# Two token-mixing branches, gated merge, output projection and gated feed-forward layer

A Trainium2 kernel in raw Bass, and a series of changes to it. Each change is traced through the code, then its result is given.

Each engine runs its own instruction block, and counting semaphores are the only order between engines. The sync queue loads weight units into `RAW` = 4 raw buffers. The scalar engine rounds each unit to a high part, a subtraction leaves the low part, and the tensor engine forms three products per unit in eight PSUM banks. The merge puts gates in banks 0 and 1 and branch results in banks 2 to 5, and then the output projection fills two banks for each of four token blocks. Every block is normalised, added to `resid`, transposed back into PSUM and split into `h_hi` and `h_lo`, which feed an eleven-trip FFN loop, whose results feed a down projection.

## The inputs

The reference program's inputs, by name, type and shape:

~~~text
x: float32 [1, 512, 1024]
meta_tokens: float32 [16, 1024]
norm_mix_pre: float32 [1, 1024]
norm_mix_post: float32 [1, 1024]
w_in: float32 [1, 1024, 5376]
rw_shift_mu: float32 [1, 1792]
rw_decay_up: float32 [1, 64, 512]
rw_decay_base: float32 [1, 512]
rw_aaa_up: float32 [1, 64, 512]
rw_aaa_base: float32 [1, 512]
rw_gate_up: float32 [1, 128, 512]
rw_k_k: float32 [1, 512]
rw_k_a: float32 [1, 512]
rw_r_k: float32 [1, 8, 64]
rw_ln_gain: float32 [1, 512]
rw_ln_bias: float32 [1, 512]
w_branch_sb: float32 [1, 512, 1024]
w_branch_rw: float32 [1, 512, 1024]
w_out: float32 [1, 1024, 1024]
norm_ffn_pre: float32 [1, 1024]
norm_ffn_post: float32 [1, 1024]
w_ffn_gate: float32 [1, 1024, 2816]
w_ffn_up: float32 [1, 1024, 2816]
w_ffn_down: float32 [1, 2816, 1024]
~~~

## The kernel

This version passes the check below. Parts that the changes do not touch are left out, as marked.

~~~python
from contextlib import ExitStack
import concourse.bass as bass
from concourse import mybir
F32 = mybir.dt.float32
F32R = mybir.dt.float32r
U8 = mybir.dt.uint8
ALU = mybir.AluOpType
ACT = mybir.ActivationFunctionType
P = 128
D = 1024
SEQ = 512
META = 16
T = META + SEQ
HALF = T // 2
KT = D // P
HD = 64
PAIRS = 4
C = 64
PAD = C - META
NC_ = 1 + SEQ // C
TP = NC_ * C
LEVELS = 6
DFF = 2816
FT = DFF // P
QB = SEQ // P
RMS_EPS = 1e-6
GN_EPS = 64e-5
DEC = 0.6065306597126334
BIG_Z = 40.0
N_ZERO = 3
HIDDEN = -1e30
SQ, SK, SV, RR, RK, RV, XWA, XG, GSB, GRW = 0, 4, 8, 12, 16, 20, 24, 25, 26, 34
V_MU, V_DB, V_AB, V_KK, V_KA, V_RK, V_LG, V_LB = 0, 14, 18, 22, 26, 30, 34, 38
NVEC = 42
K_ID, K_TRI, K_CTRI, K_BLK, K_LT, K_LE, K_IST, K_RST = 0, 128, 256, 384, 512, 576, 640, 704
NK = K_RST + T
NB = LEVELS * C
RAW = 4
SPL = 2
BLOCKS = (4, 0, 1, 2, 3)
ORDER = [("xwa", XWA, 0), ("xg", XG, 0)]
# ... lines 42 to 44 left out
N_IN = len(ORDER)
AHEAD = 3
MERGE = []
# ... lines 48 to 52 left out
U_MIX = N_IN
U_OUT = U_MIX + 3 * KT
U_FFN = U_OUT + KT
U_DOWN = U_FFN + 2 * FT
N_UNITS = U_DOWN + FT
N_FFN_LOOP = 2 * FT // RAW
assert U_FFN % SPL == 0 and 2 * FT % RAW == 0 and RAW % SPL == 0
PREP_PE = ["decay", "aaa", "norm"]
PREP_ACT = ["sig", "ksq", "aaa", "inc", "inv", "exc", "rnorm"]
PREP_DVE = ["csum", "max", "recip", "kkn", "a", "bneg", "b", "k_a", "kmod", "rk"]
PREP_POOL = ["csum_x", "kk", "chunk", "r", "k"]
INV_ITEMS = {"A": (["A"], [], ["aab", "xt0", "arb"], ["ixt"]),
# ... lines 65 to 67 left out
SEQ_ITEMS = {"B": ([], [], [], ["bh"]),
# ... lines 69 to 74 left out
ATT_ITEMS = {**{f"Q{_j}": ([f"Q{_j}"], [f"z{_j}"], [], [f"m{_j}"] if _j < 4 else []) for _j in range(5)},
             "M": ([], [], ["min1", "min0"], []),
             "E1": ([], ["exp1"], [], []), "E0": ([], ["exp0"], [], []),
             "L1": ([], ["ln1"], ["max1"], []), "L0": ([], ["ln0"], ["max0"], []),
             "H1": ([], [], ["hi1", "lo1"], []), "H0": ([], [], ["hi0", "lo0"], []),
             **{f"C{_j}": ([f"C{_j}"], [], [f"s{_j}"], []) for _j in range(5)},
             "V1": ([], ["w1"], [], []), "V0": ([], ["w0", "wm"], [], []),
             "O": (["O"], ["o"], [], [])}
ITEMS = {"inv": INV_ITEMS, "seq": SEQ_ITEMS, "att": ATT_ITEMS}
POST_ITEMS = {"mean": (["mean0", "mean1"], ["sq0", "sq1"], ["centre0", "centre1"], []),
              "var": (["var0", "var1"], ["root0", "root1"], ["recip0", "recip1"], []),
              "gate": (["gate0", "gate1"], ["gain0", "gain1"], ["norm0", "norm1"], ["bonus0", "bonus1"]),
              "out": ([], ["hi0", "hi1"], ["out0", "out1"], ["lo0", "lo1"])}
LATE = [("osb", 0), ("mean", 0), ("unit", 0), ("unit", 1), ("var", 0), ("mean", 1), ("unit", 2), ("gate", 0),
        ("out", 0), ("unit", 3), ("var", 1), ("unit", 4), ("gate", 1), ("out", 1), ("unit", 5)]
LATE += [("unit", i) for i in range(2 * AHEAD, len(MERGE))]
POST_PE, POST_ACT, POST_DVE, POST_POOL = (
    [("post", r, step) for item, r in LATE if item in POST_ITEMS for step in POST_ITEMS[item][e]] for e in range(4))
OUT_ORDER = (3, 0, 1, 2)
DOWN_ORDER = (2, 3, 0, 1)
HELD = 6
U_HELD = N_UNITS - HELD
def tail_steps(lists):
    return [f"{s}{t - i}" for t in range(QB + len(lists) - 1) for i, steps in enumerate(lists)
            if 0 <= t - i < QB for s in steps]
TAIL_1_ACT = ["sq0", "root0", "sq1", "root1", "sq_f0", "root_f0", "sq_f1", "root_f1",
              "sq2", "root2", "sq_f2", "root_f2", "sq3", "root3", "sq_f3", "root_f3"]
TAIL_1 = ["rec0", "z0", "res0", "rec1", "z1", "res1", "rec_f0", "xn0", "rec_f1", "xn1",
          "rec2", "z2", "res2", "rec_f2", "xn2", "rec3", "z3", "res3", "rec_f3", "xn3"]
TAIL_FFN = ["silu", "act", "hi", "lo"]
TAIL_2_ACT = tail_steps([["sq_a", "sq_b", "root"]])
TAIL_2 = tail_steps([["gain_a", "mean_a", "gain_b", "rec", "res_a", "res_b"]])
FFN_AT = len(TAIL_1)
LAST_AT = FFN_AT + FT * len(TAIL_FFN)
def after(steps, n, step):
    return n * len(steps) + steps.index(step) + 1
def mixing_order():
# ... lines 112 to 142 left out
MIXING = mixing_order()
LAST_C = NC_ - 1
LEFT_OUT = [("seq", LAST_C, s) for s in ("T0", "T1", "S", "bh", "kh", "decay", "s")]
MIX_PE, MIX_ACT, MIX_DVE, MIX_POOL = (
    [(kind, n, step) for kind, n, item in MIXING for step in ITEMS[kind][item][e] if (kind, n, step) not in LEFT_OUT]
    for e in range(4))
def upto(steps, kind, n, step):
    return steps.index((kind, n, step)) + 1
def build(nc, x, meta, w_in, w_sb, w_rw, w_out, w_g, w_u, w_d, decay_up, aaa_up, gate_up,
          vecs, g_mix_pre, g_mix_post, g_ffn_pre, g_ffn_post, kf, kb, out):
    with ExitStack() as ctx:
        def sem(name):
            return ctx.enter_context(nc.semaphore(name))
# ... lines 156 to 158 left out
        def sb(name, shape, dt=F32):
            size = 1
            for n in shape[1:]:
                size *= n
            size *= 1 if dt == U8 else 4
            t = nc.alloc_sbuf_tensor_at(name, shape, dt, offset=cursor[0])
            cursor[0] += (size + 31) // 32 * 32
            assert cursor[0] <= end, (name, cursor[0], end)
            return t
# ... lines 168 to 234 left out
        def st(name):
            return sb(name, [P, PAIRS, C])
# ... lines 237 to 243 left out
        NS = 1280 + SEQ
# ... lines 245 to 267 left out
        def at(offset, name, shape, dt=F32):
            cursor[0] = offset
            return sb(name, shape, dt)
# ... lines 271 to 285 left out
        psum = ctx.enter_context(nc.psum_tensor("psum", [P, 8, 512], F32))
        def bank(b, n=512):
            return psum[:, b, 0:n]
        def both(b):
            return psum[:, b:b + 2, 0:HALF]
        def halves(ap):
            return ap.rearrange("p (a b) -> p a b", a=2)
        def quads(b, n):
            return psum[:, b, 0:PAIRS * n].rearrange("p (q n) -> p q n", q=PAIRS)
# ... lines 295 to 341 left out
        def tile_of(w, f):
            return w[:, f * P:(f + 1) * P].rearrange("(k p) n -> p k n", p=P)
        def raw3(u, k=KT):
            return raw[u % RAW][:, 0:k * P].rearrange("p (k n) -> p k n", k=k)
        def load_unit(sp, u):
            if u >= RAW:
                sp.wait_ge(w_split, u - RAW + 1)
            if u < U_MIX:
                sp.dma_start(raw3(u), tile_of(w_in, ORDER[u][1])).then_inc(w_in_raw[u % RAW], 16)
            elif u < U_OUT:
                kind, j = MERGE[u - U_MIX]
                if kind == "branch":
                    half = KT // 2
                    sp.dma_start(raw3(u)[:, 0:half], tile_of(w_sb, j)).then_inc(w_in_raw[u % RAW], 16)
                    sp.dma_start(raw3(u)[:, half:KT], tile_of(w_rw, j)).then_inc(w_in_raw[u % RAW], 16)
                else:
                    f = (GSB if kind == "gate_sb" else GRW) + j
                    sp.dma_start(raw3(u), tile_of(w_in, f)).then_inc(w_in_raw[u % RAW], 16)
            elif u < U_FFN:
                k = u - U_OUT
                sp.dma_start(raw[u % RAW][:], w_out[k * P:(k + 1) * P, :]).then_inc(w_in_raw[u % RAW], 16)
            else:
                k = u - U_DOWN
                sp.dma_start(raw[u % RAW][:], w_d[k * P:(k + 1) * P, :]).then_inc(w_in_raw[u % RAW], 16)
        def split(u):
            if U_OUT + SPL <= u < U_FFN:
                return o_hi[u - U_OUT - SPL], o_lo[u - U_OUT - SPL]
            if U_HELD <= u < N_UNITS - SPL:
                return held_hi[u - U_HELD], held_lo[u - U_HELD]
            return w_hi[u % SPL], w_lo[u % SPL]
        def landed(u):
            n = sum(1 + (U_MIX <= v < U_OUT and MERGE[v - U_MIX][0] == "branch")
                    for v in range(u % RAW, u + 1, RAW))
            return 16 * n
        def hi_unit(act, u):
            act.wait_ge(w_in_raw[u % RAW], landed(u))
            if SPL <= u < U_OUT + SPL or U_FFN + SPL <= u < U_HELD:
                act.wait_ge(w_used, u - SPL + 1)
            elif U_FFN <= u < U_FFN + SPL:
                act.wait_ge(w_used, u - KT + 1)
            elif u >= N_UNITS - SPL:
                act.wait_ge(w_used, u - HELD + 1)
            nc.scalar.activation(split(u)[0][:], raw[u % RAW][:], ACT.Copy).then_inc(w_hi_done, 1)
        def lo_unit(dve, u):
            dve.wait_ge(w_hi_done, u + 1)
            hi, lo = split(u)
            nc.vector.tensor_sub(lo[:], raw[u % RAW][:], hi[:].bitcast(F32)).then_inc(w_split, 1)
        def products(u, w0, outs, xh, xl, kts, last=False):
            hi, lo = w_hi[u % SPL], w_lo[u % SPL]
            n = 0
            total = 3 * len(kts)
            for i, k in enumerate(kts):
                for w, xs in ((hi, xh), (hi, xl), (lo, xh)):
                    for o, (c0, c1) in outs:
                        mm = nc.tensor.matmul(o, w[:, (w0 + i) * P:(w0 + i + 1) * P], xs[:, k, c0:c1],
                                              start=(n == 0), stop=(n == total - 1))
                    n += 1
            return mm
        WIDTH = [SEQ - P * j for j in range(QB)] + [SEQ]
        OFF = [sum(WIDTH[:j]) for j in range(QB + 1)]
        KEYS = [(META + P * j, P) for j in range(QB)] + [(0, META)]
        PART = (slice(0, NS // 2), slice(NS // 2, NS))
        I0, I1 = (0, 2), (1, 3)
        S0, S1 = 4, 5
        CBANK, QBANK = 6, 7
        def cols(c):
            return slice(c * C, (c + 1) * C)
        def head(h):
            return slice(h * C, (h + 1) * C)
        def y_of(p):
            return ar[:, 0, p, C:TP]
        @block.sync
        def _(sp):
            sp.dma_start(xb[4][0:META, :], meta).then_inc(x_in[4], 16)
            sp.dma_start(xb[0][:], x[0:P, :]).then_inc(x_in[0], 16)
            sp.dma_start(g_row[:], g_mix_pre.to_broadcast([P, D])).then_inc(gain_in, 16)
            sp.dma_start(ident, kf[:, K_ID:K_ID + P]).then_inc(ident_in, 16)
            for b in range(1, QB):
                sp.dma_start(xb[b][:], x[b * P:(b + 1) * P, :]).then_inc(x_in[b], 16)
            load_unit(sp, 0)
            sp.dma_start(vrow[:], vecs).then_inc(vec_in, 16)
            load_unit(sp, 1)
            for dst, src in ((masks_f[:], kb), (consts[:, K_TRI:NK], kf[:, K_TRI:NK]), (lora[0:64, :], decay_up),
                             (lora[64:P, :], aaa_up), (gup[:], gate_up)):
                sp.dma_start(dst, src).then_inc(const_in, 16)
            for u in range(2, U_FFN):
                load_unit(sp, u)
                if u == U_FFN - 3:
                    sp.wait_ge(w_used, U_OUT)
                    sp.wait_ge(mrg_dve, 4 * KT)
                    for i, g in enumerate((g_mix_post, g_ffn_pre, g_ffn_post)):
                        sp.dma_start(grows[:, i, :], g.to_broadcast([P, D])).then_inc(rows_in, 16)
                    for b in OUT_ORDER:
                        sp.dma_start(resid[:, b, :], x[b * P:(b + 1) * P, :]).then_inc(resid_in, 16)
            with sp.Fori(0, N_FFN_LOOP) as i:
                for s in range(RAW):
                    sp.wait_ge(w_split, i * RAW + (U_FFN + s - RAW + 1))
                    f = i * (RAW // 2) + s // 2
                    w = (w_g, w_u)[s % 2]
                    sl = (U_FFN + s) % RAW
                    sp.dma_start(raw[sl][:, :].rearrange("p (k n) -> p k n", k=KT),
                                 w.rearrange("(k p) n -> p k n", p=P)[:, :, bass.ds(f * P, P)]
                                 ).then_inc(w_in_raw[sl], 16)
            for u in range(U_DOWN, N_UNITS):
                load_unit(sp, u)
            for n, b in enumerate(DOWN_ORDER):
                for h, part in enumerate("ab"):
                    sp.wait_ge(tail_dve, LAST_AT + TAIL_2.index(f"res_{part}{n}") + 1)
                    sp.dma_start(out[b * P:(b + 1) * P, 512 * h:512 * h + 512],
                                 resid[:, b, 512 * h:512 * h + 512]).then_inc(stored, 16)
            sp.wait_ge(stored, 32 * QB)
        @block.gpsimd
        def _(pool):
            g = nc.gpsimd
            def lo_beside(us):
                for u in us:
                    pool.wait_ge(w_hi_done, u + 1)
                    g.tensor_sub(w_lo[u % SPL][:], raw[u % RAW][:], w_hi[u % SPL][:].bitcast(F32)).then_inc(w_split, 1)
            lo_beside([0])
            pool.wait_ge(const_in, 16 * 5)
# ... lines 462 to 527 left out
        def gate_no(i):
            kind, j = MERGE[i]
            return 2 * j + (kind == "gate_rw")
        def norm_cols(b):
            return (0, META) if b == 4 else (META + P * b, P)
        @block.scalar
        def _(act):
            s_ = nc.scalar
            def norm_hi(n, width, c0, b=None):
                b = n % 4 if b is None else b
                for h in range(2):
                    act.wait_ge(n_tp, n + h + 1)
                    s_.activation(h_hi[:, 4 * h:4 * h + 4, c0:c0 + width], quads(b + h, width),
                                  ACT.Copy).then_inc(n_hi, 1)
            def square(i):
                b = BLOCKS[i]
                n = META if b == 4 else P
                act.wait_ge(x_in[b], 16)
                s_.activation(xn[b][0:n, :], xb[b][0:n, :], ACT.Square,
                              accum_out=small[0:n, b:b + 1]).then_inc(n_sq, 1)
            def root(i):
                b = BLOCKS[i]
                act.wait_ge(n_dve, 2 * i + 3)
                s_.activation(small[:, 24 + b:25 + b], small[:, 16 + b:17 + b], ACT.Sqrt).then_inc(n_rs, 1)
# ... lines 552 to 673 left out
            for kind, i in LATE:
# ... lines 675 to 680 left out
                if kind == "mean":
                    for q in range(2):
                        act.wait_ge(post_dve, upto(POST_DVE, "post", i, f"centre{q}"))
                        if i:
                            act.wait_ge(post_pe, upto(POST_PE, "post", i - 1, f"var{q}"))
                        s_.activation(ysq[q][:], y_of(2 * i + q), ACT.Square).then_inc(post_act, 1)
                if kind == "var":
                    for q in range(2):
# ... lines 689 to 703 left out
                if kind == "unit":
                    u = U_MIX + i
                    what, j = MERGE[i]
                    act.wait_ge(w_used, u + 1)
                    if what == "branch":
                        hi_unit(act, u + 2)
                        act.wait_ge(mrg_dve, 4 * j + 3)
                        s_.activation(mg_hi[:, j, :], mrg_t[0][:], ACT.Copy).then_inc(mrg_hi, 1)
                    else:
                        n = gate_no(i)
                        if j >= AHEAD:
                            act.wait_ge(mrg_dve, 4 * (j - AHEAD) + 2)
                        s_.activation(sig_t[n % (2 * AHEAD)][:], bank(n % 2), ACT.Sigmoid).then_inc(gate_out, 1)
                        hi_unit(act, u + 2)
            for k in range(KT - 2):
                hi_unit(act, U_OUT + k + 2)
            def tail_root(block, count):
                act.wait_ge(tail_act, count)
                s_.activation(small[:, 16 + block:17 + block], small[:, block:block + 1], ACT.Sqrt,
                              bias=small[:, 6:7], scale=1.0 / D).then_inc(tail_act, 1)
            def tail_square(block, t, count):
                if t < QB - 1:
                    act.wait_ge(blocks_done, t + 1)
                else:
                    act.wait_ge(w_used, U_FFN)
                s_.activation(ztok[block][:], psum[:, 2 * block:2 * block + 2, :], ACT.Square,
                              accum_out=small[:, block:block + 1]).then_inc(tail_act, 1)
                tail_root(block, count)
            act.wait_ge(eps_ok, 1)
            def out_square(n):
                tail_square(OUT_ORDER[n], n, TAIL_1_ACT.index(f"sq{n}") + 1)
            def ffn_square(n):
                b = OUT_ORDER[n]
                act.wait_ge(tail_dve, TAIL_1.index(f"res{n}") + 1)
                s_.activation(ztok[b][:], resid[:, b, :], ACT.Square,
                              accum_out=small[:, b:b + 1]).then_inc(tail_act, 1)
                tail_root(b, TAIL_1_ACT.index(f"sq_f{n}") + 1)
            def out_hi(n):
                norm_hi(10 + 2 * n, P, P * OUT_ORDER[n], 2 * OUT_ORDER[n])
            out_square(0)
            out_square(1)
            ffn_square(0)
            ffn_square(1)
            out_square(2)
            out_hi(0)
            out_hi(1)
            ffn_square(2)
            hi_unit(act, U_FFN)
            hi_unit(act, U_FFN + 1)
            out_square(3)
            out_hi(2)
            ffn_square(3)
            out_hi(3)
            with act.Fori(0, N_FFN_LOOP) as i:
                for s in range(RAW):
                    u0 = U_FFN + s
                    act.wait_ge(w_used, i * RAW + (u0 + 1))
                    if s % 2 == 0:
                        t = s // 2
                        act.wait_ge(tail_dve, i * (2 * len(TAIL_FFN)) + (FFN_AT + (t - 2) * len(TAIL_FFN) + 1))
                        s_.activation(ffn_t[t][:], bank(2 * t), ACT.Sigmoid).then_inc(f_sig, 1)
                    v = u0 + 2
                    act.wait_ge(w_in_raw[v % RAW], i * 16 + landed(v))
# ... lines 767 to 769 left out
            for t, b in enumerate(DOWN_ORDER):
# ... lines 771 to 774 left out
                act.wait_ge(tail_act, len(TAIL_1_ACT) + TAIL_2_ACT.index(f"sq_b{t}") + 1)
                act.wait_ge(tail_dve, LAST_AT + TAIL_2.index(f"mean_a{t}") + 1)
                s_.activation(small[:, 16 + b:17 + b], small[:, 8 + b:9 + b], ACT.Sqrt,
                              bias=small[:, 12 + b:13 + b], scale=1.0 / D).then_inc(tail_act, 1)
        @block.vector
        def _(dve):
            v_ = nc.vector
            def norm_lo(n, width, c0, b=None):
                b = n % 4 if b is None else b
                for h in range(2):
                    dve.wait_ge(n_hi, n + h + 1)
                    v_.tensor_sub(h_lo[:, 4 * h:4 * h + 4, c0:c0 + width], quads(b + h, width),
                                  h_hi[:, 4 * h:4 * h + 4, c0:c0 + width].bitcast(F32)).then_inc(n_lo, 1)
            def mean(i):
                b = BLOCKS[i]
                dve.wait_ge(n_sq, i + 1)
                v_.tensor_scalar(small[:, 8 + b:9 + b], small[:, b:b + 1], 1.0 / D, RMS_EPS,
                                 ALU.mult, ALU.add).then_inc(n_dve, 1)
                dve.wait_ge(n_dve, 2 * i + 2)
                v_.reciprocal(small[:, 16 + b:17 + b], small[:, 8 + b:9 + b]).then_inc(n_dve, 1)
# ... lines 795 to 809 left out
            norm_lo(8, norm_cols(3)[1], norm_cols(3)[0])
            dve.wait_ge(w_split, 1)
            lo_unit(dve, 1)
            dve.wait_ge(vec_ok, 1)
# ... lines 814 to 872 left out
            def pairs_of(ap):
                return ap.unsqueeze(1).to_broadcast([P, PAIRS, ap.shape[1]])
            for kind, n, s in MIXING:
# ... lines 876 to 916 left out
                if kind == "att" and s[0] == "H":
                    part = PART[int(s[1])]
                    dve.wait_ge(mix_dve, upto(MIX_DVE, "att", h, f"max{s[1]}"))
                    v_.tensor_copy(sp_hi[:, part], sp_[:, part]).then_inc(mix_dve, 1)
                    dve.wait_ge(mix_dve, upto(MIX_DVE, "att", h, f"hi{s[1]}"))
                    v_.tensor_sub(sp_lo[:, part], sp_[:, part], sp_hi[:, part].bitcast(F32)).then_inc(mix_dve, 1)
                if kind == "att" and s[0] == "C":
# ... lines 924 to 929 left out
            for kind, i in LATE:
                if kind == "mean":
                    for q in range(2):
                        dve.wait_ge(post_pe, upto(POST_PE, "post", i, f"mean{q}"))
                        y = y_of(2 * i + q)
                        v_.scalar_tensor_tensor(y, bank(4 + q), -1.0 / HD, y, ALU.mult, ALU.add).then_inc(post_dve, 1)
                if kind == "var":
                    for q in range(2):
# ... lines 938 to 944 left out
                if kind == "out":
                    for q in range(2):
                        dve.wait_ge(post_pool, upto(POST_POOL, "post", i, f"bonus{q}"))
                        dve.wait_ge(post_pe, upto(POST_PE, "post", i, f"gate{q}"))
                        if i:
                            dve.wait_ge(post_pool, upto(POST_POOL, "post", i - 1, f"lo{q}"))
                        v_.tensor_mul(yo[q][:], bank(2 + 2 * i + q), y_of(2 * i + q)).then_inc(post_dve, 1)
                if kind == "unit":
                    u = U_MIX + i
                    what, j = MERGE[i]
                    lo_unit(dve, u + 2)
                    if what == "branch":
                        n = 2 * j
                        dve.wait_ge(w_used, u + 1)
                        dve.wait_ge(gate_out, n + 2)
                        if j:
                            dve.wait_ge(mrg_dve, 4 * j)
                        b = 2 + 2 * (j % 2)
                        v_.tensor_mul(mrg_t[0][:], bank(b), sig_t[n % (2 * AHEAD)][:]).then_inc(mrg_dve, 1)
                        v_.tensor_mul(mrg_t[1][:], bank(b + 1), sig_t[(n + 1) % (2 * AHEAD)][:]).then_inc(mrg_dve, 1)
                        dve.wait_ge(mrg_dve, 4 * j + 2)
                        v_.tensor_add(mrg_t[0][:], mrg_t[0][:], mrg_t[1][:]).then_inc(mrg_dve, 1)
                        dve.wait_ge(mrg_hi, j + 1)
                        v_.tensor_sub(mg_lo[:, j, :], mrg_t[0][:], mg_hi[:, j, :].bitcast(F32)).then_inc(mrg_dve, 1)
            for k in range(KT - 2):
                lo_unit(dve, U_OUT + k + 2)
            def inverse(b, roots):
                dve.wait_ge(tail_act, roots)
                v_.reciprocal(small[:, 24 + b:25 + b], small[:, 16 + b:17 + b]).then_inc(tail_dve, 1)
            def normed(b, row, rec):
                dve.wait_ge(tail_dve, rec)
                v_.scalar_tensor_tensor(ztok[b][:].rearrange("p (a n) -> p a n", a=2), psum[:, 2 * b:2 * b + 2, :],
                                        small[:, 24 + b:25 + b], grows[:, row, :].rearrange("p (a n) -> p a n", a=2),
                                        ALU.mult, ALU.mult).then_inc(tail_dve, 1)
            def add_residual(b, z):
                dve.wait_ge(tail_dve, z)
                v_.tensor_add(resid[:, b, :], resid[:, b, :], ztok[b][:]).then_inc(tail_dve, 1)
            def out_norm(n):
                b = OUT_ORDER[n]
                inverse(b, TAIL_1_ACT.index(f"root{n}") + 1)
                normed(b, 0, TAIL_1.index(f"rec{n}") + 1)
                add_residual(b, TAIL_1.index(f"z{n}") + 1)
            def ffn_norm(n):
                b = OUT_ORDER[n]
                inverse(b, TAIL_1_ACT.index(f"root_f{n}") + 1)
                dve.wait_ge(tail_dve, TAIL_1.index(f"rec_f{n}") + 1)
                v_.scalar_tensor_tensor(ztok[b][:], resid[:, b, :], small[:, 24 + b:25 + b],
                                        grows[:, 1, :], ALU.mult, ALU.mult).then_inc(tail_dve, 1)
            def out_lo(n):
                norm_lo(10 + 2 * n, P, P * OUT_ORDER[n], 2 * OUT_ORDER[n])
            dve.wait_ge(rows_in, 48)
            dve.wait_ge(resid_in, 16 * QB)
            out_norm(0)
            out_norm(1)
            ffn_norm(0)
            ffn_norm(1)
            out_norm(2)
            out_lo(0)
            out_lo(1)
            ffn_norm(2)
            lo_unit(dve, U_FFN)
            lo_unit(dve, U_FFN + 1)
            out_norm(3)
            out_lo(2)
            ffn_norm(3)
            out_lo(3)
            with dve.Fori(0, N_FFN_LOOP) as i:
                per = 2 * len(TAIL_FFN)
                for s in range(RAW):
                    u0 = U_FFN + s
                    v = u0 + 2
                    dve.wait_ge(w_hi_done, i * RAW + (v + 1))
                    v_.tensor_sub(w_lo[v % SPL][:], raw[v % RAW][:], w_hi[v % SPL][:].bitcast(F32)).then_inc(w_split, 1)
                    if s % 2 == 1:
                        t = s // 2
                        at = FFN_AT + t * len(TAIL_FFN)
                        dve.wait_ge(f_sig, i * 2 + (t + 1))
                        v_.tensor_mul(ffn_t[t][:], bank(2 * t), ffn_t[t][:]).then_inc(tail_dve, 1)
                        dve.wait_ge(tail_dve, i * per + (at + 1))
                        v_.tensor_mul(ffn_u[t][:], bank(2 * t + 1), ffn_t[t][:]).then_inc(tail_dve, 1)
                        dve.wait_ge(tail_dve, i * per + (at + 2))
                        tile = i * 2 + t
                        v_.tensor_scalar(act_hi[:, bass.ds(tile, 1), :], ffn_u[t][:].unsqueeze(1), 1.0, None,
                                         ALU.mult).then_inc(tail_dve, 1)
                        dve.wait_ge(tail_dve, i * per + (at + 3))
                        v_.tensor_tensor(act_lo[:, bass.ds(tile, 1), :], ffn_u[t][:].unsqueeze(1),
                                         act_hi[:, bass.ds(tile, 1), :].bitcast(F32),
                                         ALU.subtract).then_inc(tail_dve, 1)
            for k in range(2, FT):
                lo_unit(dve, U_DOWN + k)
            for t, b in enumerate(DOWN_ORDER):
                for h, part in enumerate("ab"):
                    c = slice(512 * h, 512 * h + 512)
                    dve.wait_ge(tail_act, len(TAIL_1_ACT) + TAIL_2_ACT.index(f"sq_{part}{t}") + 1)
                    v_.tensor_mul(ztok2[b][:, c], psum[:, 2 * b + h, :], grows[:, 2, c]).then_inc(tail_dve, 1)
                    if h == 0:
                        v_.tensor_scalar(small[:, 12 + b:13 + b], small[:, b:b + 1], 1.0 / D, RMS_EPS,
                                         ALU.mult, ALU.add).then_inc(tail_dve, 1)
                inverse(b, len(TAIL_1_ACT) + TAIL_2_ACT.index(f"root{t}") + 1)
                dve.wait_ge(tail_dve, LAST_AT + TAIL_2.index(f"rec{t}") + 1)
                for h in range(2):
                    c = slice(512 * h, 512 * h + 512)
                    v_.scalar_tensor_tensor(resid[:, b, c], ztok2[b][:, c], small[:, 24 + b:25 + b], resid[:, b, c],
                                            ALU.mult, ALU.add).then_inc(tail_dve, 1)
        @block.tensor
        def _(pe):
            t_ = nc.tensor
            def norm_transpose(n, src, width, b=None):
                for h in range(2):
                    if b is None and n >= 4:
                        pe.wait_ge(n_lo, n + h - 3)
                    for k in range(4):
                        f = (4 * h + k) * P
                        mm = t_.transpose(quads((n % 4 if b is None else b) + h, width)[:, k, :], src[0:width, f:f + P],
                                          ident[0:width, 0:width])
                    mm.then_inc(n_tp, 1)
            pe.wait_ge(ident_in, 16)
            for i, b in enumerate(BLOCKS):
                pe.wait_ge(n_x, i + 1)
                norm_transpose(2 * i, xn[b][:, :], META if b == 4 else P)
            pe.wait_ge(vec_in, 16)
            t_.transpose(psum[:, 7, 0:NVEC], vrow[:], ident[0:NVEC, 0:NVEC]).then_inc(vec_tp, 1)
            pe.wait_ge(n_lo, 10)
            pe.wait_ge(vec_ok, 1)
            for u, (kind, f, p) in enumerate(ORDER):
                pe.wait_ge(w_split, u + 1)
                if u >= 2:
                    pe.wait_ge(in_out, u - 1)
# ... lines 1073 to 1075 left out
                else:
                    outs = [(bank(b, HALF), (0, HALF)), (bank(b + 1, HALF), (HALF, T))]
                products(u, 0, outs, h_hi, h_lo, range(KT)).then_inc(w_used, 1)
                q, step = divmod(u - 5, 4)
                hv = ((0, HALF), (HALF, T))
# ... lines 1081 to 1121 left out
            def heads(outs, terms):
                for p in range(PAIRS):
                    for i, (w, m) in enumerate(terms):
                        for hd in (head(0), head(1)):
                            mm = t_.matmul(outs[hd, p, :], w(hd, p), m(hd, p), start=(i == 0), stop=(i == len(terms) - 1))
                return mm
            def whole(t):
                return lambda hd, p: t[hd, p, :]
            def identity(hd, p):
                return st_id[hd, :]
            LAST = LEVELS - 1
            pe.wait_ge(tri_ok, 1)
            for kind, n, s in MIXING:
# ... lines 1135 to 1194 left out
                if kind == "att":
# ... lines 1196 to 1208 left out
                    if s[0] == "C":
# ... lines 1210 to 1220 left out
                        for part in (sp_hi, sp_lo):
                            mm = t_.matmul(psum[0:kn, CBANK, SEQ - WIDTH[j]:SEQ], tri_r[0:kn, 0:kn],
                                           part[0:kn, OFF[j]:OFF[j] + WIDTH[j]], start=(j == 3 and part is sp_hi),
                                           stop=(j == 4 and part is sp_lo), skip_group_check=True)
                        mm.then_inc(mix_pe, 1)
                    if s == "O":
                        ps = psum[rows, QBANK, :]
# ... lines 1228 to 1231 left out
                        for j in range(QB):
                            mm = t_.matmul(ps[:, SEQ - WIDTH[j]:SEQ], vtok[:, j, vc], z_h[:, OFF[j]:OFF[j] + WIDTH[j]],
                                           start=False, stop=(j == QB - 1))
                        mm.then_inc(mix_pe, 1)
            for kind, i in LATE:
                if kind == "osb":
                    pe.wait_ge(mix_act, len(MIX_ACT))
                    pe.wait_ge(mix_dve, len(MIX_DVE))
                if kind == "mean":
                    for q in range(2):
                        if i:
                            pe.wait_ge(post_dve, upto(POST_DVE, "post", i - 1, f"centre{q}"))
                        t_.matmul(bank(4 + q), blk, y_of(2 * i + q), start=True, stop=True).then_inc(post_pe, 1)
                if kind == "var":
                    for q in range(2):
                        pe.wait_ge(post_act, upto(POST_ACT, "post", i, f"sq{q}"))
                        if i:
                            pe.wait_ge(post_act, upto(POST_ACT, "post", i - 1, f"root{q}"))
                        t_.matmul(bank(6 + q), blk, ysq[q][:], start=True, stop=True).then_inc(post_pe, 1)
                if kind == "gate":
                    for q in range(2):
                        if i:
                            pe.wait_ge(post_dve, upto(POST_DVE, "post", i, f"centre{q}"))
                        f0 = (2 * i + q) * P
                        t_.matmul(bank(2 + 2 * i + q), gup[:, f0:f0 + P], sg[:, META:T], start=True, stop=True).then_inc(post_pe, 1)
                if kind == "unit":
                    u = U_MIX + i
                    what, j = MERGE[i]
                    if i == 0:
                        continue
                    pe.wait_ge(w_split, u + 1)
                    if what == "branch":
                        if j == 0:
                            pe.wait_ge(osb_l, 1)
                        if j >= 2:
                            pe.wait_ge(mrg_dve, 4 * (j - 2) + 2)
                        b = 2 + 2 * (j % 2)
                        products(u, 0, [(bank(b), (0, SEQ))], osb_hi, osb_lo, range(PAIRS))
                        if j == 0:
                            pe.wait_ge(post_dve, len(POST_DVE))
                            pe.wait_ge(post_pool, len(POST_POOL))
                        products(u, PAIRS, [(bank(b + 1), (0, SEQ))], orw_hi, orw_lo, range(PAIRS)).then_inc(w_used, 1)
                    else:
                        n = gate_no(i)
                        if n >= 2:
                            pe.wait_ge(gate_out, n - 1)
                        products(u, 0, [(bank(n % 2), (META, T))], h_hi, h_lo, range(KT)).then_inc(w_used, 1)
            def block_products(u, k, b, hi, lo, hs, n):
                wh, wl = split(u)
                for i, (xs, w) in enumerate(((hi, wh), (hi, wl), (lo, wh))):
                    for h in hs:
                        mm = t_.matmul(bank(2 * b + h), xs[:, k, P * b:P * b + P], w[:, 512 * h:512 * h + 512],
                                       start=(k == 0 and i == 0), stop=(k == n - 1 and i == 2))
                return mm
            def activated(k, b):
                if k == 0 and b == 2:
                    pe.wait_ge(tail_dve, FFN_AT + (FT - 2) * len(TAIL_FFN))
                if k == 0 and b == 0:
                    pe.wait_ge(tail_dve, LAST_AT)
            pe.wait_ge(gate_out, 2 * KT)
            def out_block(k, b):
                return block_products(U_OUT + k, k, b, mg_hi, mg_lo, range(2), KT)
            def out_transpose(n):
                pe.wait_ge(tail_dve, TAIL_1.index(f"xn{n}") + 1)
                norm_transpose(10 + 2 * n, ztok[OUT_ORDER[n]][:, :], P, 2 * OUT_ORDER[n])
            for k in range(KT):
                pe.wait_ge(w_split, U_OUT + k + 1)
                pe.wait_ge(mrg_dve, 4 * (k + 1))
                for b in OUT_ORDER[:2]:
                    mm = out_block(k, b)
                    if k == KT - 1:
                        mm.then_inc(blocks_done, 1)
            for k in range(KT):
                mm = out_block(k, OUT_ORDER[2])
            mm.then_inc(blocks_done, 1)
            out_transpose(0)
            out_transpose(1)
            for k in range(KT):
                out_block(k, OUT_ORDER[3]).then_inc(w_used, 1)
            out_transpose(2)
            out_transpose(3)
            pe.wait_ge(n_lo, 18)
            with pe.Fori(0, N_FFN_LOOP) as i:
                per = 2 * len(TAIL_FFN)
                for s in range(RAW):
                    u = U_FFN + s
                    t = s // 2
                    pe.wait_ge(w_split, i * RAW + (u + 1))
                    step = 1 + s % 2
                    pe.wait_ge(tail_dve, i * per + (FFN_AT + (t - 2) * len(TAIL_FFN) + step))
                    products(u, 0, [(bank(s), (0, SEQ))], h_hi, h_lo, range(KT)).then_inc(w_used, 1)
            early, late = DOWN_ORDER[:2], DOWN_ORDER[2:]
            turns = [(k, b) for bs in (early, late) for k in range(2) for b in bs] + \
                    [(k, b) for k in range(2, FT - HELD) for b in DOWN_ORDER]
            for k, b in turns:
                if b == DOWN_ORDER[0]:
                    pe.wait_ge(w_split, U_DOWN + k + 1)
                activated(k, b)
                mm = block_products(U_DOWN + k, k, b, act_hi, act_lo, range(2), FT)
                if b == DOWN_ORDER[-1]:
                    mm.then_inc(w_used, 1)
            for b in DOWN_ORDER:
                for h in range(2):
                    for k in range(FT - HELD, FT):
                        if b == DOWN_ORDER[0] and h == 0:
                            pe.wait_ge(w_split, U_DOWN + k + 1)
                        mm = block_products(U_DOWN + k, k, b, act_hi, act_lo, (h,), FT)
                    mm.then_inc(blocks_done, 1)
def tables():
    import numpy as np
# ... lines 1342 to 1357 left out
def kernel(**inputs):
# ... lines 1359 to 1374 left out
    args = [nc.dram_tensor(f"in_{n}", v.shape, mybir.dt.from_np(v.dtype), kind="ExternalInput").ap()
            for n, v in arrays.items()]
    out = nc.dram_tensor("out", (SEQ, D), F32, kind="ExternalOutput").ap()
# ... lines 1378 to 1381 left out
~~~

## The check

Each version is built for the chip and then run in the instruction-level simulator with its race detector on. The run must end, and the outputs must be finite and agree with the reference within bounds. A version can fail by a data race (a PSUM bank conflict among them), a semaphore race, a deadlock, NaN or inf, wrong values, a read of memory that it has not written, or a refusal by the build. The simulator fills memory that was never written with NaN and refuses most reads of bytes that still belong to an earlier tile.

## Change 1, to the kernel above

~~~diff
--- before.py
+++ after.py
@@ -90,7 +90,8 @@
 LATE += [("unit", i) for i in range(2 * AHEAD, len(MERGE))]
 POST_PE, POST_ACT, POST_DVE, POST_POOL = (
     [("post", r, step) for item, r in LATE if item in POST_ITEMS for step in POST_ITEMS[item][e]] for e in range(4))
-OUT_ORDER = (3, 0, 1, 2)
+OUT_ORDER = (0, 1, 2, 3)
+FIRST = 3 * P
 DOWN_ORDER = (2, 3, 0, 1)
 HELD = 6
 U_HELD = N_UNITS - HELD
@@ -426,7 +427,7 @@
                 sp.dma_start(dst, src).then_inc(const_in, 16)
             for u in range(2, U_FFN):
                 load_unit(sp, u)
-                if u == U_FFN - 3:
+                if u == U_FFN - 1:
                     sp.wait_ge(w_used, U_OUT)
                     sp.wait_ge(mrg_dve, 4 * KT)
                     for i, g in enumerate((g_mix_post, g_ffn_pre, g_ffn_post)):
@@ -1309,17 +1310,27 @@
             for k in range(KT):
                 out_block(k, OUT_ORDER[3]).then_inc(w_used, 1)
             out_transpose(2)
+            pe.wait_ge(n_lo, 16)
+            for s in range(2):
+                pe.wait_ge(w_split, U_FFN + s + 1)
+                products(U_FFN + s, 0, [(bank(s, FIRST), (0, FIRST))], h_hi, h_lo, range(KT))
             out_transpose(3)
             pe.wait_ge(n_lo, 18)
-            with pe.Fori(0, N_FFN_LOOP) as i:
+            for s in range(2):
+                products(U_FFN + s, 0, [(psum[:, s, FIRST:SEQ], (FIRST, SEQ))], h_hi, h_lo, range(KT)).then_inc(w_used, 1)
+            def ffn_unit(i, s):
                 per = 2 * len(TAIL_FFN)
-                for s in range(RAW):
-                    u = U_FFN + s
-                    t = s // 2
-                    pe.wait_ge(w_split, i * RAW + (u + 1))
-                    step = 1 + s % 2
-                    pe.wait_ge(tail_dve, i * per + (FFN_AT + (t - 2) * len(TAIL_FFN) + step))
-                    products(u, 0, [(bank(s), (0, SEQ))], h_hi, h_lo, range(KT)).then_inc(w_used, 1)
+                ahead, t = s // RAW, s % RAW // 2
+                u = U_FFN + s
+                pe.wait_ge(w_split, i * RAW + (u + 1))
+                step = 1 + s % 2
+                pe.wait_ge(tail_dve, i * per + (FFN_AT + ahead * per + (t - 2) * len(TAIL_FFN) + step))
+                products(u, 0, [(bank(s % RAW), (0, SEQ))], h_hi, h_lo, range(KT)).then_inc(w_used, 1)
+            with pe.Fori(0, N_FFN_LOOP - 1) as i:
+                for s in range(2, RAW + 2):
+                    ffn_unit(i, s)
+            for s in range(2, RAW):
+                ffn_unit(N_FFN_LOOP - 1, s)
             early, late = DOWN_ORDER[:2], DOWN_ORDER[2:]
             turns = [(k, b) for bs in (early, late) for k in range(2) for b in bs] + \
                     [(k, b) for k in range(2, FT - HELD) for b in DOWN_ORDER]
~~~

The change puts `OUT_ORDER` in ascending order, issues the `grows` and `resid` loads two units later, and runs the first two FFN units ahead of the loop in two column ranges. Two things are to be checked: whether `out_block` writes each PSUM bank only after the merge's last `tensor_mul` read of it, and whether `n_lo` at 16 covers all that the first `FIRST`-column products read and overwrite.

Branch `j` of the merge uses banks `b = 2 + 2 * (j % 2)` and `b + 1`. Branch 6 is the last in bank 2, and its first `tensor_mul` reads that bank and raises `mrg_dve` to 25. With `OUT_ORDER = (0, 1, 2, 3)` the k loop writes blocks 0 and 1, and block 1 is banks 2 and 3. Before `out_block(0, 1)` the tensor engine waits for `mrg_dve` at `4 * (k + 1)` = 4; its highest earlier wait is `4 * (j - 2) + 2` = 22. `w_split` at `U_OUT + 1` is raised by `lo_unit(dve, u + 2)` in unit 22 of 24, ahead of the multiplies of the last two units. Gates run `AHEAD` = 3 branches in front, so those are branches 6 and 7. Nothing orders count 25.

`n_lo` stands at 10 after the input blocks, and `out_lo(0)` to `out_lo(2)` add six. So 16 covers columns 0 to 383 and block 0's reads of banks 0 and 1.

The PSUM page of the Trainium skill makes simultaneous access by two engines to one bank and quadrant an error. The first matmul on bank 2 can meet the multiply's read there.

Verdict: it fails with a data race.

Result: the version failed with a data race.

~~~text
PsumBankConflict: PSUM bank conflict (core 0): PE WRITE(psum) and the earlier DVE READ(psum) both use PSUM bank 2, partitions 0-31, and nothing orders them: the earlier instruction is DVE instruction #416 and engine PE is only synchronized with DVE instructions through #415. Two engines may not access one 2048-byte PSUM bank within the same 32-partition quadrant at the same time, reads included and whether or not their bytes overlap (here partitions 0-127 on DVE and 0-127 on PE): the bank is one single-ported RAM per partition and the hardware does not arbitrate. On trn2 the NEFF runs to completion and NRT reports TRAINIUM_NC_ERROR_TYPE_PSUM_COLLISION (NRT_EXEC_COMPLETED_WITH_ERR, code 1004), a colliding read can return corrupted data and a colliding Activation or DVE write is mostly dropped; measured for every pairing of a PE write, an Activation read or write and a DVE read or write in one block, clean across quadrants and across banks. Order the two with a semaphore wait, or put them on different banks. (neuron-cc's scheduler fences such pairs, in a pass concourse does not run; Tile serializes the accesses to each PSUM bank.)
[cut]
~~~

## Change 2, to the kernel above

~~~diff
--- before.py
+++ after.py
@@ -90,7 +90,9 @@
 LATE += [("unit", i) for i in range(2 * AHEAD, len(MERGE))]
 POST_PE, POST_ACT, POST_DVE, POST_POOL = (
     [("post", r, step) for item, r in LATE if item in POST_ITEMS for step in POST_ITEMS[item][e]] for e in range(4))
-OUT_ORDER = (3, 0, 1, 2)
+OUT_ORDER = (0, 1, 2, 3)
+FIRST = 3 * P
+OUT_BANKS = (6, 0, 2, 4)
 DOWN_ORDER = (2, 3, 0, 1)
 HELD = 6
 U_HELD = N_UNITS - HELD
@@ -426,7 +428,7 @@
                 sp.dma_start(dst, src).then_inc(const_in, 16)
             for u in range(2, U_FFN):
                 load_unit(sp, u)
-                if u == U_FFN - 3:
+                if u == U_FFN - 1:
                     sp.wait_ge(w_used, U_OUT)
                     sp.wait_ge(mrg_dve, 4 * KT)
                     for i, g in enumerate((g_mix_post, g_ffn_pre, g_ffn_post)):
@@ -726,7 +728,7 @@
                     act.wait_ge(blocks_done, t + 1)
                 else:
                     act.wait_ge(w_used, U_FFN)
-                s_.activation(ztok[block][:], psum[:, 2 * block:2 * block + 2, :], ACT.Square,
+                s_.activation(ztok[block][:], psum[:, OUT_BANKS[block]:OUT_BANKS[block] + 2, :], ACT.Square,
                               accum_out=small[:, block:block + 1]).then_inc(tail_act, 1)
                 tail_root(block, count)
             act.wait_ge(eps_ok, 1)
@@ -739,7 +741,7 @@
                               accum_out=small[:, b:b + 1]).then_inc(tail_act, 1)
                 tail_root(b, TAIL_1_ACT.index(f"sq_f{n}") + 1)
             def out_hi(n):
-                norm_hi(10 + 2 * n, P, P * OUT_ORDER[n], 2 * OUT_ORDER[n])
+                norm_hi(10 + 2 * n, P, P * OUT_ORDER[n], OUT_BANKS[OUT_ORDER[n]])
             out_square(0)
             out_square(1)
             ffn_square(0)
@@ -973,7 +975,7 @@
                 v_.reciprocal(small[:, 24 + b:25 + b], small[:, 16 + b:17 + b]).then_inc(tail_dve, 1)
             def normed(b, row, rec):
                 dve.wait_ge(tail_dve, rec)
-                v_.scalar_tensor_tensor(ztok[b][:].rearrange("p (a n) -> p a n", a=2), psum[:, 2 * b:2 * b + 2, :],
+                v_.scalar_tensor_tensor(ztok[b][:].rearrange("p (a n) -> p a n", a=2), psum[:, OUT_BANKS[b]:OUT_BANKS[b] + 2, :],
                                         small[:, 24 + b:25 + b], grows[:, row, :].rearrange("p (a n) -> p a n", a=2),
                                         ALU.mult, ALU.mult).then_inc(tail_dve, 1)
             def add_residual(b, z):
@@ -991,7 +993,7 @@
                 v_.scalar_tensor_tensor(ztok[b][:], resid[:, b, :], small[:, 24 + b:25 + b],
                                         grows[:, 1, :], ALU.mult, ALU.mult).then_inc(tail_dve, 1)
             def out_lo(n):
-                norm_lo(10 + 2 * n, P, P * OUT_ORDER[n], 2 * OUT_ORDER[n])
+                norm_lo(10 + 2 * n, P, P * OUT_ORDER[n], OUT_BANKS[OUT_ORDER[n]])
             dve.wait_ge(rows_in, 48)
             dve.wait_ge(resid_in, 16 * QB)
             out_norm(0)
@@ -1276,11 +1278,11 @@
                         if n >= 2:
                             pe.wait_ge(gate_out, n - 1)
                         products(u, 0, [(bank(n % 2), (META, T))], h_hi, h_lo, range(KT)).then_inc(w_used, 1)
-            def block_products(u, k, b, hi, lo, hs, n):
+            def block_products(u, k, b, hi, lo, hs, n, at=None):
                 wh, wl = split(u)
                 for i, (xs, w) in enumerate(((hi, wh), (hi, wl), (lo, wh))):
                     for h in hs:
-                        mm = t_.matmul(bank(2 * b + h), xs[:, k, P * b:P * b + P], w[:, 512 * h:512 * h + 512],
+                        mm = t_.matmul(bank((2 * b if at is None else at) + h), xs[:, k, P * b:P * b + P], w[:, 512 * h:512 * h + 512],
                                        start=(k == 0 and i == 0), stop=(k == n - 1 and i == 2))
                 return mm
             def activated(k, b):
@@ -1290,10 +1292,10 @@
                     pe.wait_ge(tail_dve, LAST_AT)
             pe.wait_ge(gate_out, 2 * KT)
             def out_block(k, b):
-                return block_products(U_OUT + k, k, b, mg_hi, mg_lo, range(2), KT)
+                return block_products(U_OUT + k, k, b, mg_hi, mg_lo, range(2), KT, OUT_BANKS[b])
             def out_transpose(n):
                 pe.wait_ge(tail_dve, TAIL_1.index(f"xn{n}") + 1)
-                norm_transpose(10 + 2 * n, ztok[OUT_ORDER[n]][:, :], P, 2 * OUT_ORDER[n])
+                norm_transpose(10 + 2 * n, ztok[OUT_ORDER[n]][:, :], P, OUT_BANKS[OUT_ORDER[n]])
             for k in range(KT):
                 pe.wait_ge(w_split, U_OUT + k + 1)
                 pe.wait_ge(mrg_dve, 4 * (k + 1))
@@ -1309,17 +1311,27 @@
             for k in range(KT):
                 out_block(k, OUT_ORDER[3]).then_inc(w_used, 1)
             out_transpose(2)
+            pe.wait_ge(n_lo, 16)
+            for s in range(2):
+                pe.wait_ge(w_split, U_FFN + s + 1)
+                products(U_FFN + s, 0, [(bank(s, FIRST), (0, FIRST))], h_hi, h_lo, range(KT))
             out_transpose(3)
             pe.wait_ge(n_lo, 18)
-            with pe.Fori(0, N_FFN_LOOP) as i:
+            for s in range(2):
+                products(U_FFN + s, 0, [(psum[:, s, FIRST:SEQ], (FIRST, SEQ))], h_hi, h_lo, range(KT)).then_inc(w_used, 1)
+            def ffn_unit(i, s):
                 per = 2 * len(TAIL_FFN)
-                for s in range(RAW):
-                    u = U_FFN + s
-                    t = s // 2
-                    pe.wait_ge(w_split, i * RAW + (u + 1))
-                    step = 1 + s % 2
-                    pe.wait_ge(tail_dve, i * per + (FFN_AT + (t - 2) * len(TAIL_FFN) + step))
-                    products(u, 0, [(bank(s), (0, SEQ))], h_hi, h_lo, range(KT)).then_inc(w_used, 1)
+                ahead, t = s // RAW, s % RAW // 2
+                u = U_FFN + s
+                pe.wait_ge(w_split, i * RAW + (u + 1))
+                step = 1 + s % 2
+                pe.wait_ge(tail_dve, i * per + (FFN_AT + ahead * per + (t - 2) * len(TAIL_FFN) + step))
+                products(u, 0, [(bank(s % RAW), (0, SEQ))], h_hi, h_lo, range(KT)).then_inc(w_used, 1)
+            with pe.Fori(0, N_FFN_LOOP - 1) as i:
+                for s in range(2, RAW + 2):
+                    ffn_unit(i, s)
+            for s in range(2, RAW):
+                ffn_unit(N_FFN_LOOP - 1, s)
             early, late = DOWN_ORDER[:2], DOWN_ORDER[2:]
             turns = [(k, b) for bs in (early, late) for k in range(2) for b in bs] + \
                     [(k, b) for k in range(2, FT - HELD) for b in DOWN_ORDER]
~~~

The change reorders `OUT_ORDER`, maps output blocks to banks through `OUT_BANKS`, delays the `grows` and `resid` loads, and starts two FFN units before the loop. Two things are to be checked: whether the first two blocks' `OUT_BANKS` banks are free of pending merge reads when `out_block` writes them, and whether banks 0 and 1 are fully read before the `FIRST`-column products overwrite them.

The merge multiplies read banks 2 to 5 and its sigmoids read banks 0 and 1. `OUT_BANKS = (6, 0, 2, 4)` puts blocks 0 and 1, the first two of `OUT_ORDER`, in banks 6, 7 and 0, 1. The sigmoids are closed by `pe.wait_ge(gate_out, 2 * KT)`, all 16, and no merge read touches 6 or 7. Blocks 2 and 3 use banks 2 to 5 after the k loop, whose last wait is `mrg_dve` at 32; the last multiplies raise 26 and 30.

Banks 0 and 1 then hold block 1's transposes. `norm_hi(12, ...)` and `norm_lo(12, ...)` read them, the latter raising `n_lo` to 13 and 14. The wait at 16 is past both and covers columns 0 to 383. `out_lo(2)` needs `out_transpose(2)`, the splits of the first two FFN units and, through `out_norm(3)`, `w_used` at `U_FFN`, raised before `out_transpose(2)`; none of these waits for a later tensor-engine step, so the wait is reachable.

The second range follows `n_lo` at 18. Its `start` clears written bits of the bank, not data, and the first range is finished. Units total 2 + 10 * 4 + 2 = 44, and squares, norms, splits and transposes all index `OUT_BANKS`.

Verdict: it passes the check.

Result: the version passed the check.

## Change 3, on top of change 2

~~~diff
--- before.py
+++ after.py
@@ -428,7 +428,7 @@
                 sp.dma_start(dst, src).then_inc(const_in, 16)
             for u in range(2, U_FFN):
                 load_unit(sp, u)
-                if u == U_FFN - 1:
+                if u == U_FFN - 3:
                     sp.wait_ge(w_used, U_OUT)
                     sp.wait_ge(mrg_dve, 4 * KT)
                     for i, g in enumerate((g_mix_post, g_ffn_pre, g_ffn_post)):
~~~

The change moves the `grows` and `resid` loads, with the two waits ahead of them, from after unit `U_FFN - 1` to after unit `U_FFN - 3`. Two things are to be checked: whether `w_used` at `U_OUT` and `mrg_dve` at `4 * KT` can be reached with only the units loaded by then, and whether those waits cover every earlier use of the memory under `grows` and `resid`.

After unit `U_FFN - 3` = `U_OUT + 5` the sync queue has issued every unit through `U_OUT + 5`; that load itself waits for `w_split` at `U_OUT + 2`. Merge unit 23, the last, needs no more than `hi_unit(act, u + 2)` and `lo_unit(dve, u + 2)` with `u + 2` = `U_OUT + 1`. So the tensor engine can raise `w_used` to `U_OUT`, and the vector engine can raise `mrg_dve` to 32, with units already requested. No engine needs `rows_in` or `resid_in` before that.

`w_used` at `U_OUT` closes the products of all merge units, and `mrg_dve` at 32 closes the last subtract, which needed `mrg_hi` at 8 and `gate_out` at 16. Branch 0's second set of products followed full `post_dve` and `post_pool`, so the earlier phases are closed too. What may now run beside the loads is the splitting of `U_OUT + 2` and `U_OUT + 3` from `raw` into `o_hi` and `o_lo`. Those buffers are still read by `out_block(k, OUT_ORDER[3])`, issued after `out_transpose(1)`, which itself depends on `resid`; `raw` is refilled while `resid` is live. They cannot share bytes with the loads' destinations.

Verdict: it passes the check.

Result: the version passed the check.

## Change 4, to the kernel above

~~~diff
--- before.py
+++ after.py
@@ -426,7 +426,7 @@
                 sp.dma_start(dst, src).then_inc(const_in, 16)
             for u in range(2, U_FFN):
                 load_unit(sp, u)
-                if u == U_FFN - 3:
+                if u == U_FFN - 1:
                     sp.wait_ge(w_used, U_OUT)
                     sp.wait_ge(mrg_dve, 4 * KT)
                     for i, g in enumerate((g_mix_post, g_ffn_pre, g_ffn_post)):
~~~

The change issues the `grows` and `resid` loads, with the two waits ahead of them, after unit `U_FFN - 1` instead of after unit `U_FFN - 3`. Two things are to be checked: whether `hi_unit` may fill the last `o_hi` buffers without the `w_used` and `mrg_dve` waits preceding their loads, and whether `w_split` lets the sync queue reach the moved loads before the vector engine waits on `rows_in`.

`split` gives units `U_OUT + 6` and `U_OUT + 7` the buffers `o_hi[4]` and `o_hi[5]`, and `hi_unit` waits for nothing there except `w_in_raw`. Their loads no longer follow the two moved waits. They still wait for `w_split` at `U_OUT + 3` and `U_OUT + 4`, raised by `lo_unit` for `U_OUT + 2` and `U_OUT + 3`, which the vector engine issues after its whole `LATE` loop. The PSUM page of the Trainium skill states that this engine's queue is strict FIFO, so the subtract that brings `mrg_dve` to 32 is finished by then. The scalar engine itself waited for `w_used` at `u + 1` = `U_OUT` in the last merge unit. Both facts hold without the waits.

`load_unit` for `U_FFN - 1` needs `w_split` at `U_OUT + 4`, which comes from the second of six `lo_unit` calls, all ahead of `dve.wait_ge(rows_in, 48)`. The waits for `w_used` and `mrg_dve` that follow are already met by the merge. Three `grows` loads then give 48 and four `resid` loads give `16 * QB` = 64, so the vector engine goes on.

Verdict: it passes the check.

Result: the version passed the check.

## Change 5, on top of change 2

~~~diff
--- before.py
+++ after.py
@@ -741,7 +741,7 @@
                               accum_out=small[:, b:b + 1]).then_inc(tail_act, 1)
                 tail_root(b, TAIL_1_ACT.index(f"sq_f{n}") + 1)
             def out_hi(n):
-                norm_hi(10 + 2 * n, P, P * OUT_ORDER[n], OUT_BANKS[OUT_ORDER[n]])
+                norm_hi(10 + 2 * n, P, P * OUT_ORDER[n], 2 * OUT_ORDER[n])
             out_square(0)
             out_square(1)
             ffn_square(0)
~~~

The change makes `out_hi` pass `2 * OUT_ORDER[n]` to `norm_hi` as its first bank, where it passed `OUT_BANKS[OUT_ORDER[n]]`. Two things are to be checked: whether the banks that `norm_hi` reads are those into which `out_transpose` put the same block, and whether the `n_tp` wait orders each of these reads against every tensor-engine write to the bank it names.

`out_transpose(n)` writes block `OUT_ORDER[n]` to `OUT_BANKS[OUT_ORDER[n]]`, which is banks 6 and 7 for `n` = 0. `out_hi(0)` now hands `norm_hi` the bank `2 * 0`, so it reads banks 0 and 1, which belong to block 1.

The five input blocks bring `n_tp` to 10. `norm_transpose(10, ...)` raises it to 11 and 12 for banks 6 and 7, and `out_transpose(1)` raises it to 13 and 14 for banks 0 and 1. `norm_hi(10, ...)` waits for `n + h + 1`, that is 11 and 12. The scalar engine's preceding `blocks_done` wait at 3 is older than either transpose. On the other side, `out_transpose(1)` waits only for `tail_dve` at 10, for `xn1`, which needs `root_f1`, issued ahead of `out_hi(0)`.

So once `n_tp` is 11, the scalar engine may read bank 0 while the tensor engine transposes `ztok[1]` into it: an unordered write and read of one bank. A second fault is that `h_hi` columns 0 to 127 take block 1's data. That shows only in output values, after the unordered read has been made.

Verdict: it fails with a data race.

Result: the version failed with a data race.

~~~text
PsumBankConflict: PSUM bank conflict (core 0): Activation READ(psum) and the earlier PE WRITE(psum) both use PSUM bank 0, partitions 0-31, and nothing orders them: the earlier instruction is PE instruction #4181 and engine Activation is only synchronized with PE instructions through #4173. Two engines may not access one 2048-byte PSUM bank within the same 32-partition quadrant at the same time, reads included and whether or not their bytes overlap (here partitions 0-127 on PE and 0-127 on Activation): the bank is one single-ported RAM per partition and the hardware does not arbitrate. On trn2 the NEFF runs to completion and NRT reports TRAINIUM_NC_ERROR_TYPE_PSUM_COLLISION (NRT_EXEC_COMPLETED_WITH_ERR, code 1004), a colliding read can return corrupted data and a colliding Activation or DVE write is mostly dropped; measured for every pairing of a PE write, an Activation read or write and a DVE read or write in one block, clean across quadrants and across banks. Order the two with a semaphore wait, or put them on different banks. (neuron-cc's scheduler fences such pairs, in a pass concourse does not run; Tile serializes the accesses to each PSUM bank.)
[cut]
~~~
